# A change to a kernel

A Trainium2 kernel in Tile for eight cores. Each change is traced through the code before it is run; then its result is given, and at the end why.

## The inputs

From the reference program:

~~~python
D_MODEL = 1024
BATCH = 1
SEQ = 256
DEPTH = 2
HEAD_DIM = 64
N_ATTN_HEADS = D_MODEL // HEAD_DIM
N_DIFF_HEADS = N_ATTN_HEADS // 4
DIL_GROUPS = ((128, 1), (512, 4), (2048, 16))
HEADS_PER_DIL = (N_ATTN_HEADS - N_DIFF_HEADS) // len(DIL_GROUPS)
N_DIL_HEADS = HEADS_PER_DIL * len(DIL_GROUPS)
DIL_WIDTH = N_DIL_HEADS * HEAD_DIM
DIFF_QK_DIM = HEAD_DIM // 2
DIFF_QK_WIDTH = N_DIFF_HEADS * 2 * DIFF_QK_DIM
DIFF_V_WIDTH = N_DIFF_HEADS * HEAD_DIM
ATTN_IN_WIDTH = 3 * DIL_WIDTH + 2 * DIFF_QK_WIDTH + DIFF_V_WIDTH
ATTN_SPLITS = [DIL_WIDTH, 2 * DIL_WIDTH, 3 * DIL_WIDTH,
               3 * DIL_WIDTH + DIFF_QK_WIDTH, 3 * DIL_WIDTH + 2 * DIFF_QK_WIDTH]
BLOCK = 128
HGRN_HEADS = 8
HGRN_EXPAND = 128
HGRN_FORGET_DIM = HGRN_HEADS * HGRN_EXPAND
HGRN_VDIM = D_MODEL // HGRN_HEADS
HGRN_CHUNK = 64
HGRN_IN_WIDTH = 2 * HGRN_FORGET_DIM + 2 * D_MODEL
D_FF = 2816
N_EXPERTS = 8
TOP_K = 2
D_FF_EXPERT = 3584
N_EVEN = (DEPTH + 1) // 2
N_ODD = DEPTH // 2
def setup_float32(seed: int = 0) -> dict:
    key = jax.random.key(0)
    ks = iter(jax.random.split(key, 40))
    nrm = lambda shape, scale: jax.random.normal(next(ks), shape, F32) * scale
    gain = lambda shape: 1.0 + nrm(shape, 0.02)
    D, E, O = D_MODEL, N_EVEN, N_ODD
    return {
        "x": nrm((BATCH, SEQ, D), 1.0),
        "attn_norm": gain((E, D)),
        "attn_w_in": nrm((E, D, ATTN_IN_WIDTH), D ** -0.5),
        "dil_q_gain": gain((E, HEAD_DIM)),
        "dil_k_gain": gain((E, HEAD_DIM)),
        "diff_q_gain": gain((E, DIFF_QK_DIM)),
        "diff_k_gain": gain((E, DIFF_QK_DIM)),
        "diff_lambda_q1": nrm((E, DIFF_QK_DIM), 0.1),
        "diff_lambda_k1": nrm((E, DIFF_QK_DIM), 0.1),
        "diff_lambda_q2": nrm((E, DIFF_QK_DIM), 0.1),
        "diff_lambda_k2": nrm((E, DIFF_QK_DIM), 0.1),
        "diff_out_gain": gain((E, HEAD_DIM)),
        "attn_w_out": nrm((E, D, D), D ** -0.5),
        "ffn_norm": gain((E, D)),
        "ffn_w_gate": nrm((E, D, D_FF), D ** -0.5),
        "ffn_w_up": nrm((E, D, D_FF), D ** -0.5),
        "ffn_w_down": nrm((E, D_FF, D), D_FF ** -0.5),
        "hgrn_norm": gain((O, D)),
        "hgrn_w_in": nrm((O, D, HGRN_IN_WIDTH), D ** -0.5),
        "hgrn_lb_logits": nrm((DEPTH, HGRN_FORGET_DIM), 0.5),
        "hgrn_out_gain": gain((O, HGRN_VDIM)),
        "hgrn_w_out": nrm((O, D, D), D ** -0.5),
        "moe_norm": gain((O, D)),
        "moe_w_router": nrm((O, D, N_EXPERTS), D ** -0.5),
        "moe_w_gate": nrm((O, N_EXPERTS, D, D_FF_EXPERT), D ** -0.5),
        "moe_w_up": nrm((O, N_EXPERTS, D, D_FF_EXPERT), D ** -0.5),
        "moe_w_down": nrm((O, N_EXPERTS, D_FF_EXPERT, D), D_FF_EXPERT ** -0.5),
    }
def setup_float32(seed=0):
    import zlib
    import numpy as np
    out = dict(_drawn_inputs(seed))
    spreads = {}
    factors = {'dil_q_gain': 3.86,
     'dil_k_gain': 2.762,
     'diff_q_gain': 3.966,
     'diff_k_gain': 3.127,
     'diff_lambda_q1': 2.787,
     'diff_lambda_k1': 8.0,
     'diff_out_gain': 2.781,
     'hgrn_out_gain': 2.766,
     'ffn_norm': 3.067,
     'moe_norm': 3.418}
    for name, (base, spread) in spreads.items():
        noise = np.random.default_rng([zlib.crc32(name.encode()), seed]).standard_normal(out[name].shape)
        drawn = base * np.exp(spread * noise) if base else spread * noise
        out[name] = __import__('jax').numpy.asarray(drawn.astype(out[name].dtype))
    for name, factor in factors.items():
        out[name] = (out[name] * factor).astype(out[name].dtype)
    return out
def setup_inputs():
    return {k: jnp.asarray(v).astype(jnp.bfloat16) for k, v in setup_float32(0).items()}
~~~

## The kernel

This version passes the check below. Parts that the changes do not touch are left out, as marked.

~~~python
import contextlib
import math
import numpy as np
import ml_dtypes
import concourse.bass as bass
from concourse import mybir
from concourse.kernels.custom_comms.mesh import tile_mesh_allgather_device, tile_mesh_alltoall_device
F32 = mybir.dt.float32
F16 = mybir.dt.float16
BF = mybir.dt.bfloat16
I32 = mybir.dt.int32
U16 = mybir.dt.uint16
AF = mybir.ActivationFunctionType
ALU = mybir.AluOpType
AX = mybir.AxisListType
ALL = ("core_a", "core_b", "hbm")
RG = [list(range(8))]
# ... lines 18 to 35 left out
def const_tables():
# ... lines 37 to 44 left out
    for half in range(2):
        tq = half * 128 + np.arange(128)
        tk = (half * 128 + np.arange(256)) % 256
# ... lines 48 to 53 left out
    par = np.zeros((8, 128, 16), np.float32)
# ... lines 55 to 69 left out
class Bump:
    def __init__(self, base, size):
        self.o, self.end = base, base + size
    def __call__(self, nbytes):
        o = self.o
        self.o += (nbytes + 31) // 32 * 32
        assert self.o <= self.end, (self.o, self.end)
        return o
SZ = {F32: 4, F16: 2, BF: 2, I32: 4}
def kernel(tc, ins, outs):
# ... lines 80 to 82 left out
    ctab_d = nc.inline_tensor(cvals, name="ctabd")
# ... lines 84 to 88 left out
    bP = Bump(0, P_SZ)
# ... lines 90 to 93 left out
    with tc.sbuf_pool(name="sb", bufs=1) as pool, nc.allow_low_precision("fp16 activations"), nc.allow_non_contiguous_dma("weights"), contextlib.ExitStack() as es, tc.manual_schedule(engines={mybir.EngineType.PE, mybir.EngineType.Activation, mybir.EngineType.DVE, mybir.EngineType.SP}):
        def T(b, name, shape, dt):
            n = SZ[dt]
            for s in shape[1:]:
                n *= s
            return pool.tile(shape, dt, name=name, offset=b(n))
        idt = T(bP, "idt", [128, 128], BF)
        ctab = T(bP, "ctab", [128, 512], BF)
        id16 = T(bP, "id16", [128, 128], F16)
        blk = T(bP, "blk", [128, 134], F16)
        par = T(bP, "par", [128, 16], F32)
        an = T(bP, "an", [128, 8], BF)
# ... lines 106 to 109 left out
        col = T(bP, "col", [128, 6], F32)
        gcol = T(bP, "gcol", [128, 2], F32)
        docol = T(bP, "docol", [128, 1], F32)
        ancol = T(bP, "ancol", [128, 8], F32)
        onesb = T(bP, "onesb", [128, 128], BF)
        ones32 = T(bP, "ones32", [128, 128], F32)
# ... lines 116 to 122 stand in the diff
        idw = T(bP, "idw", [128, 136], F32)
        wrb = T(bP, "wrb", [128, 8], BF)
        idb = idt[:]
        triU = ctab[:, 0:128]
        cmask = ctab[:, 384:512]
        bE1 = Bump(E10, E1_SZ)
        wqkv = T(bE1, "wqkv", [128, 8, 12, 64], BF)
        wo = T(bE1, "wo", [128, 4, 2, 128], BF)
        bE2 = Bump(E20, E2_SZ)
        wfg = T(bE2, "wfg", [128, 8, 352], BF)
        wfu = T(bE2, "wfu", [128, 8, 352], BF)
        wfd = T(bE2, "wfd", [128, 3, 1024], BF)
        bX = Bump(X0, X_SZ)
        whi = T(bX, "whi", [128, 8, 4, 128], BF)
        who = T(bX, "who", [128, 8, 128], BF)
        v, s, g = nc.vector, nc.scalar, nc.gpsimd
        bA = Bump(GU0 + GU_SZ - 49152, 49152)
        xt = [T(bA, f"xt{i}", [128, 1024], BF) for i in range(2)]
# ... lines 141 to 153 stand in the diff
            nc.sync.dma_start(
# ... lines 155 to 161 stand in the diff
        for t, nd, nf in ((gqb, "dil_q_gain", "diff_q_gain"), (gkb, "dil_k_gain", "diff_k_gain")):
            for p0 in (0, 64):
                colload(t, 0, ins[nd], p0, 64)
            for p0 in (64, 96):
                colload(t, 1, ins[nf], p0, 32)
        gpid = g.partition_id()
        g.dma_start(out=dist[:], in_=dist_d[bass.ds((gpid % 2) * 128, 128), :])
        g.dma_start(out=par[:], in_=par_d[bass.ds(gpid * 128, 128), :])
        for i, nme in enumerate(("diff_lambda_q1", "diff_lambda_k1", "diff_lambda_q2", "diff_lambda_k2")):
            g.dma_start(out=lamb[:, i, :], in_=ins[nme][0, :].partition_broadcast(128))
        colload(dob, 0, ins["diff_out_gain"], 64, 64)
        g.dma_start(out=xo[:], in_=x2.rearrange("(i p) d -> p i d", p=128)[:, :, bass.ds(gpid * 128, 128)])
        for c, nme in enumerate(("ffn_norm", "hgrn_norm", "moe_norm", "hgrn_out_gain")):
            colload(colb, c, ins[nme], 0, 128)
        g.dma_start(out=colb[:, 4:6], in_=ins["hgrn_lb_logits"].rearrange("a d -> d a"))
        g.dma_start(out=wrb[:], in_=ins["moe_w_router"][0])
        g.dma_start(out=ctab[:], in_=ctab_d[:, 128:640])
# ... lines 179 to 184 left out
        wout = ins["attn_w_out"][0]
        for f in range(2):
            for g2 in range(2):
                b = f * 2 + g2
                q0 = g2 * 64
# ... lines 190 to 220 left out
        wz = T(bP, "wz", [128, 256], BF)
        v.memset(wz[:], 0.0)
# ... lines 223 to 225 left out
        v.memset(ones32[:], 1.0)
        id32 = idw[:, 0:128]
        epsc = T(bP, "epsc", [128, 1], F32)
        v.memset(epsc[:], EPS)
        psW = es.enter_context(tc.psum_pool(name="psW", bufs=1, reuse_waits="tile"))
        wps = psW.tile([128, 256], F32, name="wps")
        def warm(n):
            for _ in range(n):
                nc.tensor.matmul(wps[:], lhsT=wz[:, 0:128], rhs=wz[:], start=True, stop=True)
        def table(func):
            s.activation(tdum[0:1, 1:2], tdum[0:1, 0:1], func)
        table(AF.Sqrt)
        warm(20)
        with tc.psum_pool(name="psA", bufs=1, reuse_waits="tile") as ps:
            gs = T(bA, "gs", [128, 3, 8], F32)
            ghl = T(bA, "ghl", [128, 2, 8], F32)
# ... lines 242 to 271 stand in the diff
            v.tensor_copy(ebt[:, 0:1], ebt[:, 1:2])
            rsx = T(bA, "rsx", [128, 2], F32)
            s.activation(rsx[:], ssx[:], AF.Sqrt, scale=1.0 / 1024, bias=epsc[:])
            v.reciprocal(rsx[:], rsx[:])
            pq = [ps.tile([128, 128], F32, name=f"pq{f}", tag=("b2", "b6")[f]) for f in range(2)]
            pk = [ps.tile([128, 256], F32, name=f"pk{f}", tag=("b3", "b0")[f]) for f in range(2)]
            pv = ps.tile([128, 2, 256], F32, name="pv", tag="b4")
# ... lines 279 to 285 left out
            v.tensor_copy(id16[:], idb)
# ... lines 287 to 289 left out
            gk32 = T(bA, "gk32", [128, 2], F32)
            v.tensor_copy(gcol[:], gqb[:])
            v.tensor_copy(gk32[:], gkb[:])
            v.scalar_tensor_tensor(gcol[:, 0:1], gcol[:, 0:1], 0.125, gk32[:, 0:1], ALU.mult, ALU.mult)
            v.scalar_tensor_tensor(gcol[0:64, 1:2], gcol[0:64, 1:2], 0.125, gk32[0:64, 1:2], ALU.mult, ALU.mult)
# ... lines 295 to 300 stand in the diff
            for f in range(2):
                s.activation(sqq[:, f, :], pq[f][:], AF.Square, scale=0.125)
            for f in range(2):
                s.activation(sqk[:, f, :], pk[f][:], AF.Square, scale=0.125)
            kn = T(bA, "kn", [128, 2, 256], F32)
            qn = T(bA, "qn", [128, 2, 128], F32)
            s.activation(kn[:, 1, :], pk[1][:], AF.Copy)
            s.activation(qn[:, 1, :], pq[1][:], AF.Copy, scale=gcol[:, 1:2])
            vlist = [(t, z, k) for t in range(2) for z in range(2) for k in range(8)]
            def vproj(n):
                for t, z, k in vlist[:n]:
                    nc.tensor.matmul(pv[:, t, :], lhsT=(hi, lo)[z][:, k, t * 128:(t + 1) * 128], rhs=wqkv[:, k, 8:12, :], start=k + z == 0, stop=k + z == 8)
# ... lines 313 to 319 left out
            rn = T(bA, "rn", [128, 3, 5], F32)
            v.tensor_tensor(rn[:], psn[:, :, 0:5], ebt[:].unsqueeze(2).to_broadcast([128, 3, 5]), ALU.add)
            s.activation(rn[:], rn[:], AF.Sqrt)
            v.reciprocal(rn[:], rn[:])
            vproj(10)
            ex = T(bA, "ex", [128, 3, 2, 128], F32)
            v.tensor_copy(ex[:, :, 0, :].rearrange("p u (a b) -> p u a b", a=2), rn[:, :, 0:2].unsqueeze(3).to_broadcast([128, 3, 2, 64]))
            g.tensor_copy(ex[:, :, 1, 0:64], rn[:, :, 2:3].to_broadcast([128, 3, 64]))
            v.tensor_copy(ex[:, :, 1, 64:128].rearrange("p u (a b) -> p u a b", a=2), rn[:, :, 3:5].unsqueeze(3).to_broadcast([128, 3, 2, 32]))
            s.activation(qn[:, 0, :], pq[0][:], AF.Copy, scale=gcol[:, 0:1])
            s.activation(kn[:, 0, :], pk[0][:], AF.Copy)
            table(AF.Exp)
            lam = T(bA, "lam", [128, 2], F32)
            lamj = T(bA, "lamj", [128, 32], F32)
            for i in range(2):
                v.tensor_tensor_reduce(lamj[:], lamb[:, 2 * i, :], lamb[:, 2 * i + 1, :], 1.0, 0.0, ALU.mult, ALU.add, lam[:, i:i + 1])
            s.activation(lam[:], lam[:], AF.Exp)
            vs = T(bA, "vs", [128, 2, 256], F32)
            pE = [ps.tile([128, 3, 128], F32, name=f"pE{f}", tag=("b1", "b5")[f]) for f in range(2)]
            for f in (1, 0):
                for u in range(3):
                    nc.tensor.matmul(pE[f][:, u, :], lhsT=ex[:, u, f, :], rhs=id32, start=True, stop=True)
            qT = T(bA, "qT", [128, 2, 128], F32)
            kT = T(bA, "kT", [128, 2, 256], F32)
# ... lines 344 to 347 left out
            sB = ps.tile([128, 256], F32, name="sB", tag="b6")
            sD = [ps.tile([128, 256], F32, name=f"sD{i}", tag=f"b{2 + i}") for i in range(2)]
            nc.tensor.matmul(sD[0][:], lhsT=qT[64:96, 1, :], rhs=kT[64:96, 1, :], start=True, stop=True)
            nc.tensor.matmul(sD[1][:], lhsT=qT[96:128, 1, :], rhs=kT[96:128, 1, :], start=True, stop=True, tile_position=(96, 0))
# ... lines 352 to 380 stand in the diff
            v.reciprocal(Z[:, 1:3], Z[:, 1:3])
            v.tensor_tensor(Z[:, 2:3], Z[:, 2:3], nlam[:], ALU.mult)
            Pd = T(bA, "Pd", [128, 256], F32)
            v.tensor_scalar(Pd[:], Pm[:, 768:1024], Z[:, 1:2], None, ALU.mult)
            v.scalar_tensor_tensor(Pd[:], Pm[:, 1024:1280], Z[:, 2:3], Pd[:], ALU.mult, ALU.add)
            dg = T(bA, "dg", [128, 128], F32)
# ... lines 387 to 402 stand in the diff
                    nc.tensor.matmul(pp4[b][:, t, :], lhsT=Pm[:, o:o + 128], rhs=dg[:], start=True, stop=True)
            warm(4)
            for t in range(2):
                nc.tensor.matmul(pp4[3][:, t, :], lhsT=Pd[:, t * 128:(t + 1) * 128], rhs=id32, start=True, stop=True)
            v.tensor_copy(PT[:, 6:8, :], pp4[3][:])
            ptm(0)
            s.activation(PT[:, 0:2, :], pp4[0][:], AF.Copy)
            ptm(1)
            v.tensor_copy(PT[:, 2:4, :], pp4[1][:])
            pvm(3)
            s.activation(sqd[64:128, :], pm[1][64:128, :], AF.Square, scale=0.125)
            ptm(2)
            s.activation(PT[:, 4:6, :], pp4[2][:], AF.Copy)
            pvm(0)
            nc.tensor.matmul(pd[64:128, :], lhsT=blk[64:128, 70:134], rhs=sqd[64:128, :], start=True, stop=True)
            pvm(1)
            s.activation(rd[64:128, :], pd[64:128, :], AF.Sqrt, bias=epsc[64:128, :])
            v.reciprocal(rd[64:128, :], rd[64:128, :])
# ... lines 421 to 440 stand in the diff
            v.tensor_reduce(rtok[:], ss_in[:].rearrange("p r t -> p t r"), AX.X, ALU.add)
            s.activation(rtok[:], rtok[:], AF.Sqrt, bias=epsc[:], scale=1.0 / 1024)
            v.reciprocal(rtok[:], rtok[:])
        def bcast_mm(ps_tile, col_, scr):
# ... lines 445 to 451 stand in the diff
        mm = T(bP, "mm", [128, 96], F32)
        cnti = T(bP, "cnti", [1, 1], I32)
        sst_ = contextlib.ExitStack()
        psS = sst_.enter_context(tc.psum_pool(name="psS", bufs=1, reuse_waits="tile"))
        if True:
            with tc.psum_pool(name="psO", bufs=1, reuse_waits="tile") as ps:
                po = ps.tile([128, 256], F32, name="po")
                mixv = hallA[:].rearrange("p r (f t) -> p r f t", f=2)
                warm(10)
# ... lines 461 to 477 stand in the diff
                pgt = []
                for i, (f0, fn) in enumerate(FT):
                    pg = [ps.tile([128, 256], F32, name=f"pg{i}{j}", tag=f"g{2 * (i % 2) + j}") for j in range(2)]
                    for j, w in enumerate((wfg, wfu)):
                        for k in range(8):
                            nc.tensor.matmul(pg[j][0:fn, :], lhsT=w[:, k, f0:f0 + fn], rhs=hallB[:, k, :], start=k == 0, stop=k == 7)
                        if i == 0 and j == 0:
                            bcast_mm(prs, rtok, rex)
                            s.activation(rstd[:], prs[:], AF.Copy)
                    t = gu[i % 2]
                    v.tensor_tensor(t[0][0:fn, :], pg[0][0:fn, :], rstd[0:fn, :], ALU.mult)
                    s.activation(sil[i % 2][0:fn, :], t[0][0:fn, :], AF.Silu)
                    v.tensor_tensor(t[1][0:fn, :], pg[1][0:fn, :], rstd[0:fn, :], ALU.mult)
                    v.tensor_tensor(hid[0:fn, i, :], sil[i % 2][0:fn, :], t[1][0:fn, :], ALU.mult)
                snd = T(bE2, "snd", [128, 8, 256], F16)
                warm(6)
                pd2 = [ps.tile([128, 2, 256], F32, name=f"pd2{i}", tag=f"g{i}") for i in (2, 3, 0, 1)]
                for i, (f0, fn) in enumerate(FT):
# ... lines 496 to 506 stand in the diff
                tile_mesh_alltoall_device(tc, hallA[:], snd[:], replica_groups=RG)
                for b in (4, 5):
                    load_dn(b)
                pr2 = ps.tile([128, 256], F32, name="pr2", tag="g0")
# ... lines 511 to 518 stand in the diff
                lb, olb, nolb = lbv[:, 1:2], lbv[:, 2:3], lbv[:, 3:4]
                d0 = T(bH, "d0", [128, 8, 32], F32)
                d1 = T(bH, "d1", [128, 8, 32], F32)
                PTm = T(bH, "PTm", [128, 2, 64], F16)
# ... lines 523 to 529 stand in the diff
                pp = {}
                for a in (1, 0, 2, 3):
                    if a == 2:
                        pvh = ps.tile([128, 2, 128], F32, name="pvh", tag="t1")
                        for t in range(2):
                            for k in range(8):
                                nc.tensor.matmul(pvh[:, t, :], lhsT=hallB[:, k, t * 128:(t + 1) * 128], rhs=whi[:, k, 2, :], start=k == 0, stop=k == 7)
                    else:
                        pp[a] = ps.tile([128, 256], F32, name=f"pp{a}", tag=f"pp{a}")
                        for k in range(8):
                            nc.tensor.matmul(pp[a][:], lhsT=whi[:, k, a, :], rhs=hallB[:, k, :], start=k == 0, stop=k == 7)
                    if a == 1:
                        bcast_mm(prs, rtok, rex)
                        s.activation(rstd[:], prs[:], AF.Copy)
                        s.activation(lb, lbv[:, 0:1], AF.Sigmoid)
                        v.tensor_scalar(olb, lb, -1.0, 1.0, ALU.mult, ALU.add)
                        v.tensor_scalar(nolb, lb, -1.0, None, ALU.add)
                warm(8)
                nrm = {a: T(bH, f"nrm{a}", [128, 256], F32) for a in (1, 0, 3)}
                sig = {a: T(bH, f"sig{a}", [128, 256], F32) for a in (1, 0, 3)}
                kk = T(bH, "kk", [128, 256], F32)
                qs = T(bH, "qs", [128, 256], F32)
                vh = T(bH, "vh", [128, 2, 128], F16)
                G = T(bH, "G", [128, 4, 2, 32], F32)
                R = T(bH, "R", [128, 4, 2, 32], F32)
                v.tensor_tensor(nrm[1][:], pp[1][:], rstd[:], ALU.mult)
                s.activation(sig[1][:], nrm[1][:], AF.Sigmoid)
                v.tensor_scalar(d0[:].rearrange("p a b -> p (a b)"), sig[1][:], olb, lb, ALU.mult, ALU.add)
                s.activation(kk[:], sig[1][:], AF.Identity, scale=nolb, bias=olb)
# ... lines 559 to 573 left out
                QE = T(bH, "QE", [128, 4, 2, 32], F16)
# ... lines 575 to 579 left out
                v.tensor_tensor(KT[:], k4, R[:], ALU.mult)
                v.tensor_tensor(dec[:], G[:, :, 0, 31], G[:, :, 1, 31], ALU.mult)
                v.tensor_tensor(KS[:, :, 0, :], KT[:, :, 0, :], dec[:].unsqueeze(2).to_broadcast([128, 4, 32]), ALU.mult)
                v.tensor_tensor(KS[:, :, 1, :], KT[:, :, 1, :], bc(G, 1), ALU.mult)
                v.tensor_tensor(KT[:, :, 0, :], KT[:, :, 0, :], bc(G, 0), ALU.mult)
                v.tensor_tensor(QT[:, :, 0, :], QT[:, :, 0, :], bc(R, 0), ALU.mult)
                psc2 = ps.tile([128, 2, 64], F32, name="psc2", tag="t2")
                KTf = KT[:].rearrange("p a b c -> p a (b c)")
                QTf = QT[:].rearrange("p a b c -> p a (b c)")
                QEf = QE[:].rearrange("p a b c -> p a (b c)")
                pks = ps.tile([128, 2, 128], F16, name="pks", tag="t3")
# ... lines 591 to 594 left out
                kst = T(bH, "kst", [128, 2, 128], F16)
                s.activation(kst[:], pks[:], AF.Copy)
                v.copy_predicated(PTm[:], cmask.rearrange("p (a b) -> p a b", a=2).bitcast(U16), psc2[:])
                v.tensor_tensor(nrm[3][:], pp[3][:], rstd[:], ALU.mult)
                s.activation(sig[3][:], nrm[3][:], AF.Sigmoid)
                S16 = T(bH, "S16", [128, 3, 128], F16)
                S32 = T(bH, "S32", [128, 2, 128], F32)
# ... lines 602 to 604 left out
                for c in (0, 1, 2):
                    r0 = (c % 2) * 64
                    nc.tensor.matmul(kvt[c], lhsT=kst[r0:r0 + 64, c // 2, :], rhs=vh[r0:r0 + 64, c // 2, :], start=True, stop=True)
                v.tensor_copy(S32[:, 0, :], kvt[0])
                s.activation(S16[:, 0, :], kvt[0], AF.Copy)
                v.scalar_tensor_tensor(S16[:, 1, :], S32[:, 0, :], dec[:, 1:2], kvt[1], ALU.mult, ALU.add)
# ... lines 611 to 632 stand in the diff
                    nc.tensor.matmul(pso[:, t:t + 1], lhsT=so[:, t * 128:(t + 1) * 128], rhs=ones32[:, 0:1], start=True, stop=True)
# ... lines 634 to 640 stand in the diff
                os_ = T(bP, "os", [128, 256], F16)
                v.tensor_tensor(os_[:], sg[:], prb[:], ALU.mult)
                tile_mesh_allgather_device(tc, hallA[:], os_[:], "R p f -> S p R f", replica_groups=RG)
# ... lines 644 to 705 stand in the diff
                v.tensor_tensor(rt, own, M8[:, :, 1], ALU.is_ge)
                rtb = T(bP, "rtb", [128, 2], BF)
                v.tensor_copy(rtb[:], rt)
                ppos = ps.tile([128, 4], F32, name="ppos", tag="tr")
                nc.tensor.matmul(ppos[:, 0:1], lhsT=triU, rhs=rtb[:, 0:1], start=True, stop=True)
                nc.tensor.matmul(ppos[:, 1:2], lhsT=onesb[:], rhs=rtb[:, 0:1], start=True, stop=False)
# ... lines 712 to 723 stand in the diff
                for k2 in range(4):
                    pxe = ps.tile([128, 2, 256], F32, name="pxe", tag=f"r{k2}") if k2 < 2 else pgs[k2]
# ... lines 726 to 732 stand in the diff
                        s.activation(xe[k2][:], pxe[:], AF.Copy)
                v.tensor_tensor(mm[:, 80:82], M8[:, :, 0], M8[:, :, 1], ALU.add)
                v.scalar_tensor_tensor(mm[:, 82:84], own, 2.0, mm[:, 80:82], ALU.mult, ALU.subtract)
                v.tensor_tensor(mm[:, 82:84], mm[:, 82:84], rtok[:], ALU.mult)
                s.activation(gate, mm[:, 82:84], AF.Tanh, scale=0.5)
                v.tensor_scalar(gate, gate, 0.5, 0.5, ALU.mult, ALU.add)
                v.tensor_tensor(gate, gate, rt, ALU.mult)
                for t in range(2):
                    v.tensor_scalar(selg[:, t, :], ctab[:, 128:384], pos[:, t:t + 1], gate[:, t:t + 1], ALU.is_equal, ALU.mult)
        if True:
            NB = 4
            silm = [T(bP, f"silm{i}", [128, 256], BF) for i in range(2)]
            for f in range(28):
                pg = pgs[f % NB]
                b, fo = f // 4, (f % 4) * 128
                for j in range(2):
                    for k in range(8):
                        nc.tensor.matmul(pg[:, j, :].shape_from_register(sr), lhsT=wgu[b][j][:, k, fo:fo + 128], rhs=xe[k // 2][:, k % 2, :].shape_from_register(sr), start=k == 0, stop=k == 7)
                s.activation(silm[f % 2][:], pg[:, 0, :], AF.Silu)
# ... lines 752 to 754 left out
            pst = ps.tile([128, 2, 256], BF, name="pst", tag="tr")
            for t in range(2):
                for st in range(2):
                    nc.tensor.transpose(pst[:, st, t * 128:(t + 1) * 128], selg[:, t, st * 128:(st + 1) * 128], idb)
            v.tensor_copy(sg2[:], pst[:])
            sndm = [T(Bump(X0 + 14336 + 2048 * i, 2048), f"sndm{i}", [128, 8, 2, 64], F16) for i in range(2)]
            bY = Bump(sel_off, 2048)
# ... lines 762 to 806 left out
~~~

## The check

Each version is built for the chip and then run in the instruction-level simulator with its race detector on. The run must end, and the outputs must be finite and agree with the reference within bounds. A version can fail by a data race, a semaphore race, a deadlock, NaN or inf, wrong values, a read of memory that it has not written, or a refusal by the build. The simulator fills memory that was never written with NaN and refuses most reads of bytes that still belong to an earlier tile. Tile gives a tile its slot at its first write; tiles of one tag take their slots in the order in which the code first writes them, while other ready work may be reordered; a deadlock over slots is found when the kernel is built. The race detector takes semaphore waits and drains, with what follows from them, as order. Queue order serves between TensorE's matmuls and transposes, except in the row-tile case below; on another engine it does not order a compute instruction's write after an earlier compute instruction's read, whatever the distance. It also counts as data races, when nothing orders them, two engines on one PSUM bank and 32-partition quadrant, reads included; two matmuls from different row tiles of one tiling mode into one bank and quadrant; and two Pool instructions in which different Q7 cores both read or both write the same 16 partitions, the cores being counted from each operand's start partition. A wait on an engine's compute instruction covers its earlier compute instructions. Most reads of SBUF or PSUM bytes last written under another tensor's name are refused, padding included.

## Change 1, to the kernel above

~~~diff
--- before.py
+++ after.py
@@ -116,7 +116,7 @@
         hallA = T(bP, "hallA", [128, 8, 256], F16)
         hallB = T(bP, "hallB", [128, 8, 256], F16)
         ssA = [T(bP, f"ssA{i}", [128, 8, 2], F32) for i in range(2)]
-        L9 = T(bP, "L9", [128, 8, 18], F32)
+        L9 = T(bP, "L9", [128, 8, 16], F32)
         hown = [T(bP, f"hown{i}", [128, 256], F32) for i in range(3)]
         hgs = T(bP, "hgs", [128, 256], F16)
         sst = T(bP, "sst", [128, 2], F32)
@@ -141,13 +141,15 @@
         xo = T(bA, "xo", [128, 2, 128], BF)
         dist = T(bA, "dist", [128, 1024], BF)
         lamb = T(bA, "lamb", [128, 4, 32], BF)
-        nc.sync.dma_start(out=idt[:], in_=ctab_d[:, 0:128])
+        x2 = ins["x"][0]
+        for i in range(2):
+            nc.sync.dma_start(out=xt[i][:], in_=x2[i * 128:(i + 1) * 128, :])
+        nc.scalar.dma_start(out=idt[:], in_=ctab_d[:, 0:128])
+        nc.scalar.dma_start(out=an[:], in_=ins["attn_norm"].rearrange("o (k p) -> p (o k)", p=128))
         spid = nc.sync.partition_id()
-        shalf = spid % 2
         sgrp = spid // 2
-        x2 = ins["x"][0]
-        nc.sync.dma_start(out=xt[0][:], in_=x2[bass.ds(shalf * 128, 128), :])
-        nc.sync.dma_start(out=xt[1][:], in_=x2[bass.ds(128 - shalf * 128, 128), :])
+        ahalf = s.partition_id() % 2
+        vhalf = v.partition_id() % 2
         win = ins["attn_w_in"][0]
         for i, c in enumerate((0, 1, 2, 9, 3, 4, 5, 10, 6, 7, 8, 11)):
             dst = {9: 3, 10: 7, 11: 11}.get(c, c // 3 * 4 + c % 3)
@@ -155,7 +157,6 @@
                 out=wqkv[:, :, dst, :],
                 in_=win[:, c * 256:(c + 1) * 256].rearrange("(k p) (h j) -> p k h j", p=128, h=4)[:, :, bass.ds(sgrp, 1), :].rearrange("p k h j -> p k (h j)"),
             )
-        g.dma_start(out=an[:], in_=ins["attn_norm"].rearrange("o (k p) -> p (o k)", p=128))
         g.dma_start(out=blk[:], in_=blk_d[:, :])
         def colload(t, c, ap, p0, n):
             g.dma_start(out=t[p0:p0 + n, c:c + 1], in_=ap.rearrange("o d -> d o"))
@@ -242,30 +243,30 @@
             hi_off = bA.o
             hi = T(bA, "hi", [128, 8, 256], F16)
             lo = T(bA, "lo", [128, 8, 256], F16)
+            junk_off = bA.o
             junk = T(bA, "junk", [128, 1024], BF)
-            x_off = bA.o
             xsb = T(bA, "xsb", [128, 8, 256], BF)
             ssx = T(bA, "ssx", [128, 2], F32)
-            for i in range(2):
-                pt = ps.tile([128, 8, 128], BF, name=f"ptx{i}", tag=f"b{i}")
-                for k in range(8):
-                    nc.tensor.transpose(pt[:, k, :], xt[i][:, k * 128:(k + 1) * 128], idb)
-                if i == 0:
-                    s.activation(xsb[:, :, 0:128], pt[:], AF.Copy)
-            v.tensor_copy(id32, idb)
-            v.tensor_copy(xsb[:, :, 128:256], pt[:])
             blk32 = T(bA, "blk32", [128, 6], F32)
             v.tensor_copy(ancol[:], an[:])
             v.tensor_scalar(gs[:, 0, :], ancol[:], float(2 ** 21 + 1), None, ALU.mult)
             v.tensor_tensor(gs[:, 1, :], gs[:, 0, :], ancol[:], ALU.subtract)
             v.tensor_tensor(ghl[:, 0, :], gs[:, 0, :], gs[:, 1, :], ALU.subtract)
             v.tensor_tensor(ghl[:, 1, :], ancol[:], ghl[:, 0, :], ALU.subtract)
+            v.tensor_copy(id32, idb)
+            for i in range(2):
+                pt = ps.tile([128, 8, 128], BF, name=f"ptx{i}", tag=f"b{i}")
+                for k in range(8):
+                    nc.tensor.transpose(pt[:, k, :], xt[i][:, k * 128:(k + 1) * 128], idb)
+                if i == 0:
+                    s.activation(xsb[:, :, bass.ds(ahalf * 128, 128)], pt[:], AF.Copy)
+            v.tensor_copy(xsb[:, :, bass.ds(128 - vhalf * 128, 128)], pt[:])
             for k in range(8):
                 v.tensor_scalar(hi[:, k, :], xsb[:, k, :], ghl[:, 0, k:k + 1], None, ALU.mult)
             for k in range(8):
                 v.tensor_scalar(lo[:, k, :], xsb[:, k, :], ghl[:, 1, k:k + 1], None, ALU.mult)
             for i in range(2):
-                s.activation(junk[:], xt[i][:], AF.Square, accum_out=ssx[:, i:i + 1])
+                s.activation(junk[:], xt[i][:], AF.Square, accum_out=ssx[:, bass.ds((ahalf if i == 0 else 1 - ahalf), 1)])
             bias = T(bA, "bias", [128, 4, 256], F32)
             ebt = T(bA, "ebt", [128, 3], F32)
             v.tensor_scalar(ebt[:, 1:3], ssx[:], EPS / 1024, EPS * EPS, ALU.mult, ALU.add)
@@ -295,6 +296,7 @@
             v.scalar_tensor_tensor(gcol[64:128, 1:2], gcol[64:128, 1:2], 32.0 ** -0.5, gk32[64:128, 1:2], ALU.mult, ALU.mult)
             for i in (3, 0, 1, 2):
                 v.tensor_scalar(bias[:, i, :], dist[:, i * 256:(i + 1) * 256], par[:, i:i + 1], None, ALU.mult)
+            sqq_off = bA.o
             sqq = T(bA, "sqq", [128, 2, 128], F32)
             sqk = T(bA, "sqk", [128, 2, 256], F32)
             psn = ps.tile([128, 3, 8], F32, name="psn", tag="b5")
@@ -352,29 +354,29 @@
             nc.tensor.matmul(sB[:], lhsT=qT[64:128, 0, :], rhs=kT[64:128, 0, :], start=True, stop=True)
             nc.tensor.matmul(sA[:, 256:512], lhsT=qT[0:64, 1, :], rhs=kT[0:64, 1, :], start=True, stop=True)
             nc.tensor.matmul(sA[:, 0:256], lhsT=qT[0:64, 0, :], rhs=kT[0:64, 0, :], start=True, stop=True)
+            ptx = ps.tile([128, 256], BF, name="ptxo", tag="b1")
+            for i in range(2):
+                nc.tensor.transpose(ptx[:, i * 128:(i + 1) * 128], xo[:, i, :], idb)
             vproj(16)
             nlam = T(bA, "nlam", [128, 1], F32)
             v.tensor_tensor(nlam[:], lam[:, 1:2], lam[:, 0:1], ALU.subtract)
             v.tensor_scalar(nlam[:], nlam[:], -LAM_INIT, None, ALU.add)
             v.tensor_scalar(docol[64:128, :], dob[64:128, :], 1.0 - LAM_INIT, None, ALU.mult)
-            ptx = ps.tile([128, 256], BF, name="ptxo", tag="b1")
-            for i in range(2):
-                nc.tensor.transpose(ptx[:, i * 128:(i + 1) * 128], xo[:, i, :], idb)
             sc = T(bA, "sc", [128, 1280], F32)
             mx = T(bA, "mx", [128, 4], F32)
-            Pm = T(Bump(hi_off, 8192), "Pm", [128, 1280], F32)
+            Pm = T(Bump(junk_off, 6144), "Pm", [128, 1280], F32)
             Z = T(bA, "Z", [128, 3], F32)
             for i in range(2):
                 o = 768 + 256 * i
                 v.tensor_tensor_reduce(sc[:, o:o + 256], sD[i][:], bias[:, 3, :], 1.0, -3e38, ALU.add, ALU.max, mx[:, 1 + i:2 + i])
                 v.tensor_scalar(mx[:, 1 + i:2 + i], mx[:, 1 + i:2 + i], -1.0, None, ALU.mult)
                 s.activation(Pm[:, o:o + 256], sc[:, o:o + 256], AF.Exp, bias=mx[:, 1 + i:2 + i], accum_out=Z[:, 1 + i:2 + i])
-            for t in range(2):
-                s.activation(vs[:, t, :], pv[:, t, :], AF.Copy, scale=rsx[:, t:t + 1])
             v.tensor_tensor_reduce(sc[:, 512:768], sB[:], bias[:, 2, :], 1.0, -3e38, ALU.add, ALU.max, mx[:, 3:4])
             v.tensor_tensor_reduce(sc[:, 0:512], sA[:], bias[:, 0:2, :].rearrange("p a b -> p (a b)"), 1.0, -3e38, ALU.add, ALU.max, mx[:, 0:1])
             v.tensor_scalar(mx[:, 0:1], mx[:, 0:1], mx[:, 3:4], -1.0, ALU.max, ALU.mult)
             s.activation(Pm[:, 0:768], sc[:, 0:768], AF.Exp, bias=mx[:, 0:1], accum_out=Z[:, 0:1])
+            for t in range(2):
+                s.activation(vs[:, t, :], pv[:, t, :], AF.Copy, scale=rsx[:, t:t + 1])
             xT = T(bP, "xT", [128, 256], F32)
             s.activation(xT[:], ptx[:], AF.Copy)
             table(AF.Sqrt)
@@ -387,16 +389,19 @@
             v.reciprocal(Z[:, 0:1], Z[:, 0:1])
             v.tensor_scalar(dg[:], id32, Z[:, 0:1], None, ALU.mult)
             pp4 = [ps.tile([128, 2, 128], F32, name=f"ppt{b}", tag=("b5", "b1", "b6", "b2")[b]) for b in range(4)]
-            PT = T(Bump(x_off, 4096), "PT", [128, 8, 128], F32)
+            PT = T(Bump(hi_off, 4096), "PT", [128, 8, 128], F32)
             pm = [ps.tile([128, 128], F32, name=f"pm{f}", tag=("b3", "b4")[f]) for f in range(2)]
+            pm2 = [None]
             pd = ps.tile([128, 128], F32, name="pd", tag="b0")
             mixs = T(bA, "mixs", [128, 2, 128], F16)
             sqd = T(bA, "sqd", [128, 128], F16)
             rd = T(bA, "rd", [128, 128], F32)
             def pvm(b):
                 f, g2 = b // 2, b % 2
-                for t in range(2):
-                    nc.tensor.matmul(pm[f][g2 * 64:(g2 + 1) * 64, :], lhsT=vs[:, t, b * 64:(b + 1) * 64], rhs=PT[:, 2 * b + t, :], start=t == 0, stop=t == 1)
+                if b == 2:
+                    pm2[0] = ps.tile([128, 128], F32, name="pm2", tag="b2")
+                for t in range(2):
+                    nc.tensor.matmul((pm2[0] if b == 2 else pm[f])[g2 * 64:(g2 + 1) * 64, :], lhsT=vs[:, t, b * 64:(b + 1) * 64], rhs=PT[:, 2 * b + t, :], start=t == 0, stop=t == 1)
             def ptm(b):
                 for t in range(2):
                     o = (0, 512, 256)[b] + t * 128
@@ -421,20 +426,23 @@
             v.scalar_tensor_tensor(mixs[64:128, 1, :], pm[1][64:128, :], docol[64:128, :], rd[64:128, :], ALU.mult, ALU.mult)
             pvm(2)
             s.activation(mixs[:, 0, :], pm[0][:], AF.Copy)
-            v.tensor_copy(mixs[0:64, 1, :], pm[1][0:64, :])
+            v.tensor_copy(mixs[0:64, 1, :], pm2[0][0:64, :])
             v.tensor_copy(col[:], colb[:])
             v.tensor_copy(idw[:, 128:136], wrb[:])
+            xTg = T(Bump(sqq_off, 1024), "xTg", [128, 256], F32)
+            v.tensor_scalar(xTg[:], xT[:], col[:, 0:1], None, ALU.mult)
         tile_mesh_allgather_device(tc, hallA[:], mixs[:].rearrange("p f t -> p (f t)"), "R p f -> S p R f", replica_groups=RG)
-        def send_h(h, gc, hall, ss_in):
+        def send_h(pnew, hprev, hgprev, gc, h, hall, ss_in):
+            v.scalar_tensor_tensor(hgs[:], pnew[:], gc, hgprev[:], ALU.mult, ALU.add)
+            v.tensor_tensor(h[:], pnew[:], hprev[:], ALU.add)
             s.activation(hsq[:], h[:], AF.Square)
-            v.tensor_scalar(hgs[:], h[:], gc, None, ALU.mult)
             pr = psS.tile([128, 2], F32, name="pssr", tag="prs")
             for t in range(2):
                 nc.tensor.matmul(pr[:, t:t + 1], lhsT=hsq[:, t * 128:(t + 1) * 128], rhs=onesb[:, 0:1], start=True, stop=True)
             s.activation(sst[:], pr[:], AF.Copy)
             with tc.collective(replica_groups=RG, shared_outs=[hall[:], ss_in[:]], sems=2) as cc:
+                i1 = cc.remote_dma_broadcast_einops(hall[:], hgs[:], remote_sem=cc.sems[1], repeat="R p f -> S p R f")
                 i0 = cc.remote_dma_broadcast_einops(ss_in[:], sst[:], remote_sem=cc.sems[0], repeat="R p f -> S p R f")
-                i1 = cc.remote_dma_broadcast_einops(hall[:], hgs[:], remote_sem=cc.sems[1], repeat="R p f -> S p R f")
                 cc.wait_inc(cc.sems[0], i0, acquire=[ss_in[:]])
                 cc.wait_inc(cc.sems[1], i1, acquire=[hall[:]])
         def rstd_token(ss_in):
@@ -445,7 +453,12 @@
             v.tensor_copy(scr[:], col_[:].unsqueeze(2).to_broadcast([128, 2, 128]))
             for t in range(2):
                 nc.tensor.matmul(ps_tile[:, t * 128:(t + 1) * 128], lhsT=scr[:, t, :], rhs=id32, start=True, stop=True)
+        hsq_off = bP.o
         hsq = T(bP, "hsq", [128, 256], BF)
+        g2row = T(Bump(hsq_off, 512), "g2row", [128, 128], F32)
+        h1g, h1T_, hg32 = hown
+        h1Tg = h1T_[:].rearrange("p (t d) -> p t d", t=2)
+        h3t = T(bP, "h3t", [128, 2, 128], F32)
         rstd = T(bP, "rstd", [128, 256], F32)
         rtok = T(bP, "rtok", [128, 2], F32)
         rex = T(bP, "rex", [128, 2, 128], F32)
@@ -461,17 +474,18 @@
                 for n in range(8):
                     h, f = n // 2, n % 2
                     nc.tensor.matmul(po[:], lhsT=wo[:, h, f, :], rhs=mixv[:, 2 * h:2 * h + 2, f, :], start=n == 0, stop=n == 7)
-                v.tensor_tensor(hown[0][:], po[:], xT[:], ALU.add)
+                send_h(po, xT, xTg, col[:, 0:1], hown[0], hallB, ssA[0])
             for b in range(4, 7):
                 load_gu(b)
-            send_h(hown[0], col[:, 0:1], hallB, ssA[0])
             with tc.psum_pool(name="psF", bufs=1, reuse_waits="tile") as ps:
                 FT = [(0, 128), (128, 128), (256, 96)]
                 bFF = Bump(E10, 16384)
                 hid = T(bE2, "hid", [128, 3, 256], F16)
                 gu = [[T(bFF, f"gu{i}{j}", [128, 256], F32) for j in range(2)] for i in range(2)]
                 sil = [T(bFF, f"silf{i}", [128, 256], F32) for i in range(2)]
-                warm(14)
+                h0g = T(bE2, "h0g", [128, 256], F32)
+                v.tensor_scalar(h0g[:], hown[0][:], col[:, 1:2], None, ALU.mult)
+                warm(16)
                 rstd_token(ssA[0])
                 table(AF.Silu)
                 prs = psS.tile([128, 256], F32, name="prs", tag="prs")
@@ -496,11 +510,8 @@
                     for d in range(8):
                         nc.tensor.matmul(pd2[d // 2][:, d % 2, :], lhsT=wfd[0:fn, i, d * 128:(d + 1) * 128], rhs=hid[0:fn, i, :], start=i == 0 and d % 2 == 0, stop=i == 2 and d % 2 == 1)
                         if i == 2 and d % 2 == 1:
-                            if d == 7:
-                                v.tensor_copy(snd[:, 6, :], pd2[3][:, 0, :])
-                                s.activation(snd[:, 7, :], pd2[3][:, 1, :], AF.Copy)
-                            elif d == 3:
-                                s.activation(snd[:, 2:4, :], pd2[1][:], AF.Copy)
+                            if d % 4 == 3:
+                                s.activation(snd[:, d - 1:d + 1, :], pd2[d // 2][:], AF.Copy)
                             else:
                                 v.tensor_copy(snd[:, d - 1:d + 1, :], pd2[d // 2][:])
                 table(AF.Sqrt)
@@ -511,8 +522,7 @@
                 warm(16)
                 for r in range(8):
                     nc.tensor.matmul(pr2[:], lhsT=id16[:], rhs=hallA[:, r, :], start=r == 0, stop=r == 7)
-                v.tensor_tensor(hown[1][:], pr2[:], hown[0][:], ALU.add)
-            send_h(hown[1], col[:, 1:2], hallB, ssA[1])
+                send_h(pr2, hown[0], h0g, col[:, 1:2], hown[1], hallB, ssA[1])
             with tc.psum_pool(name="psH", bufs=1, reuse_waits="tile") as ps:
                 bH = Bump(E10, E1_SZ)
                 lbv = T(bP, "lbv", [128, 4], F32)
@@ -523,7 +533,17 @@
                 g.memset(d1[:], 0.0)
                 g.memset(PTm[:], 0.0)
                 v.tensor_tensor(lbv[:, 0:1], col[:, 5:6], col[:, 4:5], ALU.subtract)
-                warm(14)
+                ph1 = ps.tile([128, 2, 128], F32, name="ph1", tag="t2")
+                for t in range(2):
+                    nc.tensor.matmul(ph1[:, t, :], lhsT=hown[1][:, t * 128:(t + 1) * 128], rhs=id32, start=True, stop=True)
+                v.tensor_scalar(rex[:, 0, :], id32, col[:, 2:3], None, ALU.mult)
+                pg2 = ps.tile([128, 128], F32, name="pg2", tag="t3")
+                nc.tensor.matmul(pg2[:], lhsT=ones32[:], rhs=rex[:, 0, :], start=True, stop=True)
+                s.activation(h3t[:], ph1[:], AF.Copy)
+                v.tensor_scalar(h1g[:], hown[1][:], col[:, 2:3], None, ALU.mult)
+                v.tensor_copy(g2row[:], pg2[:])
+                v.tensor_tensor(h1Tg, h3t[:], g2row[:].unsqueeze(1).to_broadcast([128, 2, 128]), ALU.mult)
+                warm(6)
                 rstd_token(ssA[1])
                 table(AF.Sigmoid)
                 prs = psS.tile([128, 256], F32, name="prs2", tag="prs")
@@ -611,22 +631,16 @@
                 v.scalar_tensor_tensor(S32[:, 1, :], S32[:, 0, :], dec[:, 1:2], kvt[1], ALU.mult, ALU.add)
                 v.scalar_tensor_tensor(S16[:, 2, :], S32[:, 1, :], dec[:, 2:3], kvt[2], ALU.mult, ALU.add)
                 po2 = [ps.tile([128, 2, 64], F32, name=f"po{i}", tag=("pp0", "t2")[i]) for i in range(2)]
-                oo = T(bH, "oo", [128, 256], F32)
                 so = T(bH, "so", [128, 256], F32)
-                poi = ps.tile([128, 256], F32, name="poi", tag="t3")
-                def intra(c):
+                so4 = so[:].rearrange("p (a b c) -> p a b c", a=2, b=2)
+                for c in (0, 2, 1, 3):
                     r0 = (c % 2) * 64
-                    nc.tensor.matmul(po2[c % 2][:, c // 2, :], lhsT=vh[r0:r0 + 64, c // 2, :], rhs=PTm[r0:r0 + 64, c // 2, :], start=True, stop=True)
-                for c in (0, 2, 1, 3):
-                    intra(c)
+                    nc.tensor.matmul(po2[c % 2][:, c // 2, :], lhsT=vh[r0:r0 + 64, c // 2, :], rhs=PTm[r0:r0 + 64, c // 2, :], start=c < 2, stop=False)
                 for c in (1, 2, 3):
-                    nc.tensor.matmul(poi[:, c * 64:(c + 1) * 64], lhsT=S16[:, c - 1, :], rhs=QEf[:, c, :], start=True, stop=True)
+                    nc.tensor.matmul(po2[c % 2][:, c // 2, :], lhsT=S16[:, c - 1, :], rhs=QEf[:, c, :], start=False, stop=c >= 2)
                 table(AF.Sqrt)
-                oo4 = oo[:].rearrange("p (a b c) -> p a b c", a=2, b=2)
-                s.activation(oo4[:, :, 0, :], po2[0][:], AF.Copy)
-                s.activation(oo4[:, :, 1, :], po2[1][:], AF.Copy)
-                v.tensor_tensor(oo[:, 64:256], oo[:, 64:256], poi[:, 64:256], ALU.add)
-                s.activation(so[:], oo[:], AF.Square)
+                s.activation(so4[:, :, 0, :], po2[0][:], AF.Square)
+                s.activation(so4[:, :, 1, :], po2[1][:], AF.Square)
                 warm(8)
                 pso = ps.tile([128, 2], F32, name="pso", tag="t1")
                 for t in range(2):
@@ -634,7 +648,9 @@
                 ro = T(bH, "ro", [128, 2], F32)
                 s.activation(ro[:], pso[:], AF.Sqrt, bias=epsc[:], scale=1.0 / 128)
                 sg = T(bH, "sg", [128, 256], F32)
-                v.scalar_tensor_tensor(sg[:], sig[3][:], col[:, 3:4], oo[:], ALU.mult, ALU.mult)
+                sg4, sig4 = (x_[:].rearrange("p (a b c) -> p a b c", a=2, b=2) for x_ in (sg, sig[3]))
+                for i in range(2):
+                    v.scalar_tensor_tensor(sg4[:, :, i, :], sig4[:, :, i, :], col[:, 3:4], po2[i][:], ALU.mult, ALU.mult)
                 v.reciprocal(ro[:], ro[:])
                 prb = ps.tile([128, 256], F32, name="prb", tag="pp1")
                 bcast_mm(prb, ro, rex)
@@ -644,62 +660,60 @@
                 for b in (0, 1, 2, 3):
                     load_dn(b)
                 ph = ps.tile([128, 256], F32, name="ph", tag="t1")
+                phT = [ps.tile([128, 128], F32, name=f"phT{t}", tag=("t2", "t3")[t]) for t in range(2)]
+                pl = ps.tile([128, 2, 8], F32, name="pl", tag="pp0")
+                hgT = hgs[:].rearrange("p (t d) -> p t d", t=2)
+                plw = T(bP, "plw", [128, 2, 8], F32)
+                def h2T(t):
+                    for r in range(8):
+                        nc.tensor.matmul(phT[t][:], lhsT=hallA[:, r, t * 128:(t + 1) * 128], rhs=who[:, r, :], start=r == 0, stop=r == 7)
                 warm(14)
                 for r in range(8):
                     nc.tensor.matmul(ph[:], lhsT=who[:, r, :], rhs=hallA[:, r, :], start=r == 0, stop=r == 7)
-                v.tensor_tensor(hown[2][:], ph[:], hown[1][:], ALU.add)
+                v.scalar_tensor_tensor(hg32[:], ph[:], col[:, 2:3], h1g[:], ALU.mult, ALU.add)
+                h2T(0)
+                for t in range(2):
+                    nc.tensor.matmul(pl[:, t, :], lhsT=hg32[:, t * 128:(t + 1) * 128], rhs=idw[:, 128:136], start=True, stop=True)
+                h2T(1)
+                s.activation(plw[:], pl[:], AF.Copy)
+                for t in range(2):
+                    v.tensor_tensor(rex[:, t, :], phT[t][:], g2row[:], ALU.mult)
+                    v.tensor_tensor(hgT[:, t, :], rex[:, t, :], h1Tg[:, t, :], ALU.add)
+                for t in range(2):
+                    v.tensor_tensor(h3t[:, t, :], phT[t][:], h3t[:, t, :], ALU.add)
+                    s.activation(rex[:, t, :], h3t[:, t, :], AF.Square, accum_out=sst[:, t:t + 1])
             bM = Bump(X0, X_SZ)
             hidm = T(bM, "hidm", [128, 28, 256], BF)
             xe = [T(bM, f"xe{k}", [128, 2, 256], BF) for k in range(4)]
             sel_off = bM.o
-            sel = T(bM, "sel", [128, 2, 256], F16)
+            sel = T(bM, "sel", [128, 2, 256], BF)
             selg = T(bM, "selg", [128, 2, 256], BF)
             sg2 = T(bM, "sg2", [128, 2, 256], BF)
-            hg32 = hown[1]
-            h3t = T(bP, "h3t", [128, 2, 128], F32)
             hallT = hallB[:].rearrange("p (t r) d2 -> p t r d2", t=2).rearrange("p t r (q d) -> p t (r q) d", q=2)
-            hgT = hgs[:].rearrange("p (t d) -> p t d", t=2)
-            plw = T(bP, "plw", [128, 2, 9], F32)
-            sq32 = hown[0]
+            hb = hallT.bitcast(BF)
             sst_.close()
             ps = sst_.enter_context(tc.psum_pool(name="psM", bufs=1, reuse_waits="tile"))
             pgs = [ps.tile([128, 2, 256], F32, name=f"pgm{i}") for i in range(4)]
             if True:
-                v.tensor_scalar(hg32[:], hown[2][:], col[:, 2:3], None, ALU.mult)
-                s.activation(sq32[:], hown[2][:], AF.Square)
-                ptm_ = [ps.tile([128, 137], F32, name=f"ptm{t}", tag=f"r{t}") for t in range(2)]
-                for t in range(2):
-                    tk = slice(t * 128, (t + 1) * 128)
-                    nc.tensor.matmul(ptm_[t][:, 0:136], lhsT=hg32[:, tk], rhs=idw[:], start=True, stop=True)
-                for t in range(2):
-                    tk = slice(t * 128, (t + 1) * 128)
-                    nc.tensor.matmul(ptm_[t][:, 136:137], lhsT=sq32[:, tk], rhs=ones32[:, 0:1], start=True, stop=True)
-                v.tensor_copy(hgT[:, 0, :], ptm_[0][:, 0:128])
-                s.activation(hgT[:, 1, :], ptm_[1][:, 0:128], AF.Copy)
-                v.tensor_copy(plw[:, 0, :], ptm_[0][:, 128:137])
-                v.tensor_copy(plw[:, 1, :], ptm_[1][:, 128:137])
-                with tc.collective(replica_groups=RG, shared_outs=[hallT, L9[:]], sems=2) as cc:
+                with tc.collective(replica_groups=RG, shared_outs=[hallT, L9[:], ssA[0][:]], sems=3) as cc:
                     i0 = cc.remote_dma_broadcast_einops(L9[:], plw[:].rearrange("p t e -> p (t e)"), remote_sem=cc.sems[0], repeat="R p f -> S p R f")
                     i1 = cc.remote_dma_broadcast_einops(hallT, hgT, remote_sem=cc.sems[1], repeat="R p t d -> S p t R d")
+                    i2 = cc.remote_dma_broadcast_einops(ssA[0][:], sst[:], remote_sem=cc.sems[2], repeat="R p f -> S p R f")
                     cc.wait_inc(cc.sems[0], i0, acquire=[L9[:]])
+                    cc.wait_inc(cc.sems[2], i2, acquire=[ssA[0][:]])
                     cc.wait_inc(cc.sems[1], i1, acquire=[hallT])
-                ph3 = ps.tile([128, 2, 128], F32, name="ph3", tag="tr")
-                for t in range(2):
-                    nc.tensor.transpose(ph3[:, t, :], hown[2][:, t * 128:(t + 1) * 128], id32)
-                s.activation(h3t[:], ph3[:], AF.Copy)
                 for p_ in pgs:
-                    v.memset(p_[:], 0.0)
-                warm(14)
-                lg = mm[:, 0:18].rearrange("p (t e) -> p t e", t=2)
-                v.tensor_reduce(mm[:, 0:18], L9[:].rearrange("p r f -> p f r"), AX.X, ALU.add)
-                s.activation(rtok[:], lg[:, :, 8], AF.Sqrt, bias=epsc[:], scale=1.0 / 1024)
-                table(AF.Silu)
+                    for j in range(2):
+                        nc.tensor.matmul(p_[:, j, :], lhsT=wz[:, 0:128], rhs=wz[:], start=True, stop=True)
+                warm(4)
+                lg = mm[:, 0:16].rearrange("p (t e) -> p t e", t=2)
+                v.tensor_reduce(mm[:, 0:16], L9[:].rearrange("p r f -> p f r"), AX.X, ALU.add)
                 L = mm[:, 20:36].rearrange("p (a b) -> p a b", a=2)
                 M8 = mm[:, 36:52].rearrange("p (a b) -> p a b", a=2)
                 t16 = mm[:, 52:68].rearrange("p (a b) -> p a b", a=2)
                 own, gate, rt, rtr = mm[:, 68:70], mm[:, 70:72], mm[:, 72:74], mm[:, 74:76]
                 pos = mm[:, 76:79]
-                v.tensor_tensor(t16, lg[:, :, 0:8], par[:, 4:12].unsqueeze(1).to_broadcast([128, 2, 8]), ALU.mult)
+                v.tensor_tensor(t16, lg, par[:, 4:12].unsqueeze(1).to_broadcast([128, 2, 8]), ALU.mult)
                 v.tensor_reduce(own, t16, AX.X, ALU.add)
                 for t in range(2):
                     v.max(M8[:, t, :], lg[:, t, 0:8])
@@ -712,12 +726,14 @@
                 nc.tensor.matmul(ppos[:, 1:2], lhsT=triU, rhs=rtb[:, 1:2], start=False, stop=True)
                 nc.tensor.matmul(ppos[:, 2:3], lhsT=onesb[:], rhs=rtb[:, 0:1], start=True, stop=False)
                 nc.tensor.matmul(ppos[:, 2:3], lhsT=onesb[:], rhs=rtb[:, 1:2], start=False, stop=True)
-                v.reciprocal(rtok[:], rtok[:])
-                v.tensor_tensor(rtr, rt, rtok[:], ALU.mult)
                 v.tensor_copy(pos, ppos[:, 0:3])
                 v.tensor_scalar(cnti[:], ppos[0:1, 2:3], 1.0, 256.0, ALU.max, ALU.min)
                 for t in range(2):
-                    v.tensor_scalar(sel[:, t, :], ctab[:, 128:384], pos[:, t:t + 1], rtr[:, t:t + 1], ALU.is_equal, ALU.mult)
+                    v.tensor_scalar(sel[:, t, :], ctab[:, 128:384], pos[:, t:t + 1], rt[:, t:t + 1], ALU.is_equal, ALU.mult)
+                rstd_token(ssA[0])
+                table(AF.Silu)
+                v.tensor_scalar(hb[:, 0, :, :], hallT[:, 0, :, :], rtok[:, 0:1], None, ALU.mult)
+                s.activation(hb[:, 1, :, :], hallT[:, 1, :, :], AF.Copy, scale=rtok[:, 1:2])
                 nreg = nc.tensor.value_load(cnti[0:1, 0:1], min_val=1, max_val=256)
                 sr = nc.tensor.shape_register(0)
                 nc.tensor.move_shape([sr], [[(1, nreg)]])
@@ -726,7 +742,7 @@
                     for j in range(2):
                         k = 2 * k2 + j
                         for t in range(2):
-                            nc.tensor.matmul(pxe[:, j, :], lhsT=hallT[:, t, k, :], rhs=sel[:, t, :], start=t == 0, stop=t == 1)
+                            nc.tensor.matmul(pxe[:, j, :].shape_from_register(sr), lhsT=hb[:, t, k, :], rhs=sel[:, t, :].shape_from_register(sr), start=t == 0, stop=t == 1)
                     if k2 % 2 == 0:
                         v.tensor_copy(xe[k2][:], pxe[:])
                     else:
~~~

### Trace

1. Hunks, in order.
- `L9` shrinks from 18 to 16 columns.
- Start-up loads: `xt` in natural order; `idt` and `an` move to the scalar queue; core parity is read on ACT and DVE.
- Front end: `xsb` and `ssx` written at register offsets; the `ancol`/`gs`/`ghl` chain moves up; `junk_off` replaces `x_off`; `sqq_off` is recorded.
- Attention: `ptx` ahead of `vproj(16)`; `Pm` at `junk_off`; `vs` later; `PT` at `hi_off`; new PSUM tile `pm2` on tag b2; `xTg` over `sqq`.
- `send_h`: new operands, `hgs` straight from PSUM, send order swapped.
- Persistent tiles: `g2row` over `hsq`, three `hown` aliases, `h3t` earlier, `h0g` in `bE2`.
- FFN: evacuation engines, `send_h` inside the pool.
- HGRN: `ph1`, `pg2` on t2, t3; intra and inter sums share `po2`; `oo`, `poi` go.
- After the gather: `phT`, `pl`, transposed residual; `ptm_`, `ph3` go; three-way collective with `ssA[0]`.
- MoE: `pgs` zeroed by matmul; `sel` BF; `hb` in place over `hallB`; the `pxe` matmuls get `shape_from_register(sr)`.

2. Does the own half still land first? On an even core `ahalf`=0: `xt[0]` goes to columns 0..127, and `xt[1]` to 128 - 0 = 128. On an odd core `xt[0]` goes to 128 and `xt[1]` to 128 - 128 = 0. `ssx` takes column `ahalf` for i=0 and `1 - ahalf` for i=1. Both cases fill every column once, own half first, as before.

3. Do the aliases fit? `junk` is 2048 bytes and `xsb` 8*256*2 = 4096, together 6144; `Pm` needs 5120. `hi` is 4096 bytes and `PT` 8*128*4 = 4096. `sqq` is 1024 and `xTg` 1024. `hsq` is 512 and `g2row` 512. `Pm` is written in 768:1024, 1024:1280 and 0:768 before its reads. `xsb`'s readers are the hi/lo products, upstream of all scores. `hi` is last read by `vproj`, and its matmuls precede the `PT` writes in code, so the write carries a tracked dependency. `hsq` is last read in the second `send_h`; `g2row` is first written after it.

4. `pm2`: tag b2 holds `pq[0]`, then `sD[0]`, then `pp4[3]`, then `pm2`, in that written order. `pp4[3]` is read by `v.tensor_copy(PT[:, 6:8, :], pp4[3][:])` before `pvm(2)`. `pvm(2)` has f=1, g2=0, writes partitions 0..63, and `pm2[0][0:64, :]` reads exactly those. No cycle arises on the tag.

5. `send_h`: `pnew` is the only PSUM tensor input of each DVE instruction. `xTg` = xT*g0, so `hgs` = po*g0 + xT*g0, the old product. `xTg` lies in the late weight area; `load_gu(4..6)` now comes after its read. `h0g` brings `bE2` to 5632+5632+6144+1536+4096+1024 = 24064 bytes; `E2_SZ` stands in left-out lines, so no sum closes here. `load_dn`'s destinations are left out as well.

6. `po2` accumulation. Order c = 0, 2, 1, 3 with start for c=0 and c=1 only: c=0 clears its bank's bits, and c=2 finds clear bits and overwrites, as the Trainium skill's PSUM page says of a matmul without `first_mm`. Inter c=2 adds to `po2[0]`, c=1 and c=3 to `po2[1]`. Row tiles: c=0,2 sit on rows 0..63 and write only `po2[0]`; c=1,3 sit on rows 64..127 and write only `po2[1]`. The inter matmuls use all 128 rows, a different tiling mode, so the named row-tile conflict of one mode does not arise, and queue order serves. ACT's Square and DVE's product read the same bank; both are tile accesses, and Tile serialises same-bank pairs of two engines.

7. Residual algebra. `ph1` transposes h1 to tokens; `pg2` broadcasts g2 along rows; `h1Tg` overwrites `hown[1]` after its matmul, ACT and DVE readers. `hown[0]` becomes `h1g` after `h0g` and the h1 sum have read it. Then `hg32` = ph*g2 + h1*g2, `pl` is [128 tokens, 8] per t, and `sst` receives the token sums of squares. `plw` has 2*8 = 16 values, matching `L9`. `phT` takes t2 and t3 after `po2[1]` and the earlier t3 tile; `pl` takes pp0 after `po2[0]`. Those uses are coherent.

8. MoE zeroing. The old `v.memset(p_[:], 0.0)` becomes, for each of the four `pgs`, two matmuls of zeros over 256 columns. j=1's start clears bits but not data, so the 512 columns hold zeros under the `pgm` names. A full read after a shorter matmul is thus covered for `pgs`.

9. Are all `pxe` tiles covered by that? The allocation is `pxe = ps.tile([128, 2, 256], F32, name="pxe", tag=f"r{k2}") if k2 < 2 else pgs[k2]`. For k2=2 and 3 it is `pgs[2]`, `pgs[3]`, zeroed. For k2=0 and 1 it is a fresh tile on r0 and r1. Formerly its matmuls wrote `pxe[:, j, :]`, all 256 columns for j=0 and 1. Now the output is `pxe[:, j, :].shape_from_register(sr)`, with `sr` set by `move_shape([sr], [[(1, nreg)]])`.

10. The count. `cnti` is the number of tokens routed to this core's expert, clamped to 1..256. With 256 tokens, two choices each and eight experts, the average is 512/8 = 64. Even a heavily loaded expert would need every token to reach 256. Take n = 64: for k2=0, j=0 the matmuls write columns 0..63; j=1 writes 256..319 of the bank. Columns 64..255 and 320..511 receive nothing.

11. The reader: `v.tensor_copy(xe[k2][:], pxe[:])` for k2=0 reads all 512 columns; for k2=1 `s.activation(xe[k2][:], pxe[:], AF.Copy)` does the same on r1. Can anything else have filled r0 or r1 under that name? The removed `ptm_` tiles were the earlier users of those tags; they are gone, and would have had another name. The printed lines from `pxe = ...` to `for j in range(2):` are adjacent in numbering (725, then 726), so no memset fits between them. The banks last held tiles of pools now closed, so the bytes belong to other tensors, or were never written.

12. Does harmlessness of the surplus columns matter? The gate/up matmuls read `xe` also through `shape_from_register(sr)`, so those columns would not be multiplied there. The refusal falls on the PSUM read itself, earlier, at `pxe[:]`.

13. Remaining: `sel` in BF holds exact 0/1; `hb` rewrites `hallT` in place, elementwise, two bytes to two bytes, under the same tile. `rstd_token(ssA[0])` follows the acquire of `ssA[0]`. Nothing further appears.

14. Weighing. The partly written `pxe` on r0 and r1, read whole, is met on every schedule and on any core with n below 256. The unseen `E2_SZ` is one earlier risk, and nothing printed supports it. The forecast is a refused read of stale or unwritten PSUM at the k2=0 copy.

Verdict before the run: it reads memory that it has not written, or goes out of bounds (chance of passing: 7 in 100).

### Result

The version read memory that it had not written, or went out of bounds.

~~~text
concourse.bass_interp.WorkerFailure: Worker process crashed during simulation: 1 (exit code 1), 2 (exit code 1), 3 (exit code 1), 4 (exit code 1), 5 (exit code 1), 6 (exit code 1), 7 (exit code 1), 8 (exit code 1)
Worker 1 raised RuntimeError: Attempt to read data for psum tensor pxe_1412 (id: 64) accessed memory that's potentially conflicting with
- pv_441 (line 279, id: 8)
- ph_1284 (line 662, id: 55)
(The other workers' errors are in this exception's `raised`, and on stderr.)
~~~

## Trying a fix

Steps 9 to 11 found it: pxe_1412 on r0 or r1 is written only to the register's count and read whole, so the rest still belongs to pv_441 and ph_1284. A repair can fill all 512 columns under pxe's name; zero matmuls keep the shortened gather.

~~~diff
--- before.py
+++ after.py
@@ -742,4 +742,6 @@
                     for j in range(2):
                         k = 2 * k2 + j
+                        if k2 < 2:
+                            nc.tensor.matmul(pxe[:, j, :], lhsT=wz[:, 0:128], rhs=wz[:], start=True, stop=True)
                         for t in range(2):
                             nc.tensor.matmul(pxe[:, j, :].shape_from_register(sr), lhsT=hb[:, t, k, :], rhs=sel[:, t, :].shape_from_register(sr), start=t == 0, stop=t == 1)
~~~

Each half of the two fresh tiles receives 256 zero columns before the short gather, so the whole-tile copies read pxe's own bytes. The start flag for j=1 clears bits, not the finished j=0 data, and TensorE queue order serves between the writes. No space or tag is added. The risk left is a race later in the run, or wrong values, such as from the shared po2 banks or the reused ssA[0]; wrong values are reported only once the run reaches its end. Chance of passing: 77 in 100.

The patched version passed the check.

The run confirms that pre-zeroing both fresh tiles is enough for the check, and that no race or wrong value elsewhere in the change was hidden behind the refusal; the patched version was not run on a chip. The patch cures the fault and keeps the shortened gather. It adds four zero matmuls of 256 columns each, which stand inside the gather loop. No single hunk was tested alone.

## Why change 1 failed

The deciding rule is the check's: most reads of bytes last written under another tensor's name are refused, and a whole-tile copy's is. Before the change, full-width matmuls wrote every column of `pxe`. On a chip the surplus columns would hold old PSUM data copied into `xe`. The printed gate/up reads are register-limited too, so those columns appear unused there, but the later consumers are left out; not run.

The trace in hindsight. The forecast was right, and steps 9 to 11 decided it. Which of k2 = 0 or 1 was refused is not stated; k2 = 0 is likely, being first. Step 10's 64 tokens is an average, not a known count; the result confirms only that the written part fell short. Step 5 rested on left-out lines for `E2_SZ` and `load_dn`; the build reached simulation, so the `E2_SZ` space is settled. The patched version's pass settles, for the check, the question about `load_dn` in step 5 and those about `po2`, `pm2` and the aliases in steps 3, 4 and 6.

To carry over. When a matmul's output is cut to a register-held length, check that every column that a later read takes was written under that tile's name, for each allocation the loop may choose.
